# A change to a kernel

A Trainium2 kernel in raw Bass. Each change is traced through the code before it is run; then its result is given, and at the end why.

## The inputs

From the reference program:

~~~python
D_MODEL = 1024
BATCH = 1
SEQ = 1024
DEPTH = 1
HEAD_DIM = 64
N_HEADS = D_MODEL // HEAD_DIM
N_SB_HEADS = N_HEADS // 2
N_DSA_HEADS = N_HEADS - N_SB_HEADS
SB_WIDTH = N_SB_HEADS * HEAD_DIM
DSA_WIDTH = N_DSA_HEADS * HEAD_DIM
MIX_WIDTH = SB_WIDTH + DSA_WIDTH
KV_LORA = D_MODEL // 4
N_IDX_HEADS = 4
IDX_DIM = 64
TOPK_MAX = 256
Q_BLOCK = 128
D_FF = -(-8 * D_MODEL // (3 * 256)) * 256
RMS_EPS = 1e-6
IN_SIZES = (SB_WIDTH, SB_WIDTH, SB_WIDTH,
            DSA_WIDTH, KV_LORA,
            N_IDX_HEADS * IDX_DIM, IDX_DIM,
            N_IDX_HEADS)
IN_COLS = sum(IN_SIZES)
kernel_name = "hybrid_stickbreak_dsa_adaln_block"
_drawn_inputs = setup_inputs
def setup_inputs(seed: int = 0) -> dict:
    key = jax.random.key(seed)
    ks = jax.random.split(key, 20)
    nrm = lambda k, shape, s: jax.random.normal(k, shape, jnp.float32) * s
    gain = lambda k, shape: 1.0 + nrm(k, shape, 0.02)
    L, D = DEPTH, D_MODEL
    return {
        "x": nrm(ks[0], (BATCH, SEQ, D), 1.0),
        "c": nrm(ks[1], (BATCH, D), 1.0),
        "w_mod": nrm(ks[2], (L, D, 6 * D), 0.5 * D ** -0.5),
        "b_mod": nrm(ks[3], (L, 6 * D), 0.02),
        "norm1_gain": gain(ks[4], (L, D)),
        "norm2_gain": gain(ks[5], (L, D)),
        "w_in": nrm(ks[6], (L, D, IN_COLS), D ** -0.5),
        "kv_gain": gain(ks[7], (L, KV_LORA)),
        "w_uk": nrm(ks[8], (L, KV_LORA, HEAD_DIM), KV_LORA ** -0.5),
        "w_uv": nrm(ks[9], (L, KV_LORA, HEAD_DIM), KV_LORA ** -0.5),
        "sb_out_gain": gain(ks[10], (L, SB_WIDTH)),
        "dsa_out_gain": gain(ks[11], (L, DSA_WIDTH)),
        "w_o": nrm(ks[12], (L, MIX_WIDTH, D), MIX_WIDTH ** -0.5),
        "w_gate": nrm(ks[13], (L, D, D_FF), D ** -0.5),
        "w_up": nrm(ks[14], (L, D, D_FF), D ** -0.5),
        "w_down": nrm(ks[15], (L, D_FF, D), D_FF ** -0.5),
        "w_mod_final": nrm(ks[16], (D, 2 * D), 0.5 * D ** -0.5),
        "b_mod_final": nrm(ks[17], (2 * D,), 0.02),
        "final_gain": gain(ks[18], (D,)),
    }
def setup_inputs(seed=0):
    import zlib
    import numpy as np
    out = dict(_drawn_inputs(seed))
    spreads = {}
    factors = {'norm2_gain': 8.0,
     'kv_gain': 8.0,
     'sb_out_gain': 23.408,
     'dsa_out_gain': 24.233,
     'final_gain': 8.796,
     'b_mod_final': 2.94}
    for name, (base, spread) in spreads.items():
        noise = np.random.default_rng([zlib.crc32(name.encode()), seed]).standard_normal(out[name].shape)
        drawn = base * np.exp(spread * noise) if base else spread * noise
        out[name] = __import__('jax').numpy.asarray(drawn.astype(out[name].dtype))
    for name, factor in factors.items():
        out[name] = (out[name] * factor).astype(out[name].dtype)
    return out
~~~

## The kernel

This version passes the check below. Parts that the changes do not touch are left out, as marked.

~~~python
from contextlib import ExitStack
import concourse.bass as bass
from concourse import mybir
F32 = mybir.dt.float32
F32R = mybir.dt.float32r
I32 = mybir.dt.int32
ALU = mybir.AluOpType
ACT = mybir.ActivationFunctionType
AX = mybir.AxisListType
P = 128
SEQ = 1024
D = 1024
NT = SEQ // P
KD = D // P
HD = 64
NH = 8
NPAIR = NH // 2
# ... lines 18 to 24 left out
HALF = SEQ // 2
# ... lines 26 to 31 left out
R_BMOD, R_N1, R_N2, R_KV, R_SBG, R_DG, R_C, R_BF, R_FG = 0, 48, 56, 64, 66, 70, 74, 82, 98
# ... lines 33 to 36 left out
class Sems:
    def __init__(self, nc):
        self.nc, self.used = nc, []
    def sem(self, name):
        self.used.append(self.nc.alloc_semaphore(name=name))
        return self.used[-1]
# ... lines 43 to 46 left out
    def sems(self, name, n):
        return [self.sem(f"{name}{i}") for i in range(n)]
def sbuf(nc, ctx, name, shape, dt=F32):
    return ctx.enter_context(nc.sbuf_tensor(name, shape, dt))
def psum(nc, ctx, name, shape, dt=F32):
    return ctx.enter_context(nc.psum_tensor(name, shape, dt))
# ... lines 53 to 55 left out
def tile_products(pe, ps, wh, wl, xh, xl, halves=2):
# ... lines 57 to 63 left out
def phase0(nc, k, g, A, base, then):
    at = lambda name, shape, kb, dt=F32, more=0: nc.alloc_sbuf_tensor_at(name, shape, dt, offset=base + 1024 * kb + more)
    wm = [at("wm0", [P, KD, HALF], 80), at("wm1", [P, KD, HALF], 64)]
# ... lines 67 to 94 left out
    rs = k.sem("rstd1_ready")
# ... lines 96 to 116 left out
    def gpsimd(pool):
# ... lines 118 to 122 left out
        pool.affine_select(out=g.ident[:], in_=g.ident[:], compare_op=ALU.not_equal, fill=1.0,
                           base=0, pattern=[[-1, P]], channel_multiplier=1).then_inc(const_ready, 1)
        pool.affine_select(out=g.tneg_f[:], in_=g.tneg_f[:], compare_op=ALU.is_ge, fill=0.0,
                           base=0, pattern=[[-1, P]], channel_multiplier=1).then_inc(const_ready, 1)
# ... lines 127 to 234 left out
def phase1(nc, k, g, A, scr, before, load_first_head):
    with ExitStack() as ctx:
        lath = sbuf(nc, ctx, "lat_hi", [P, 2, SEQ], F32R)
        latl = sbuf(nc, ctx, "lat_lo", [P, 2, SEQ], F32R)
        raw = sbuf(nc, ctx, "win_raw", [P, 2, KD, P])
        wh = sbuf(nc, ctx, "win_hi", [P, 2, KD, P], F32R)
# ... lines 241 to 310 left out
        NF = 2 * 4
# ... lines 312 to 360 left out
        def first_products(pe, n):
            f, t = n // KD, n % KD
            x = slice(HALF * f, HALF * f + HALF)
            if n == 0:
                pe.wait_ge(before.mbs, 1)
                pe.wait_ge(wlo, 2)
            pe.wait_ge(before.los, n + 1)
            for j in range(2):
                for w, h in ((wh, g.hTh), (wh, g.hTl), (wl, g.hTh)):
                    last = pe.matmul(ps_p[:, j, x], w[:, j, t, :], h[:, t, x],
                                     start=(t == 0 and w is wh and h is g.hTh), stop=(t == KD - 1 and w is wl))
                if n == 2 * KD - 1:
                    last.then_inc(proj, 1)
# ... lines 374 to 427 left out
        def scalar(act):
# ... lines 429 to 489 left out
            for i in range(NT):
                act.activation(rl[:, 0, P * i:P * i + P], ps_s[:, 1, P * i:P * i + P], ACT.Copy,
                               scale=g.rkv[:, i:i + 1]).then_inc(kvt, 1)
# ... lines 493 to 515 left out
        def gpsimd(pool):
# ... lines 517 to 537 left out
            for i in range(NT):
# ... lines 539 to 543 left out
                pool.affine_select(out=s, in_=s, compare_op=ALU.is_ge, fill=-BIG if i < 2 else -3e38,
                                   base=0, pattern=[[-1, P]], channel_multiplier=1).then_inc(dgm, 1)
# ... lines 546 to 621 left out
        def vector(dve):
# ... lines 623 to 642 left out
            NB = NT - 2
# ... lines 644 to 715 left out
        p.first_loads, p.first_highs, p.first_lows, p.first_products = first_loads, first_highs, first_lows, first_products
# ... lines 717 to 721 left out
def attention_plan(heads, lead, extra, slots):
# ... lines 723 to 733 left out
    done_by = [max(n for n, u in enumerate(units) if u[0] == gr) + 1 for gr in range(nr // 4)]
    bank, follows, row_follows, last, used = {}, {}, {}, {}, {}
    for r in range(steps):
# ... lines 737 to 744 left out
        for x, e in enumerate(events):
# ... lines 746 to 749 left out
    return rows, units, of_step, end, done_by, bank, follows, row_follows
def attention(nc, k, g, A, scr, p1, base):
    NZ, LEAD, VSTEP = 3, 4, 3
    SBR, SBG, SBP = NH * NT, 2 * NH, NPAIR
    lag = lambda gr: 5 if upper(gr) else 3
    def extra(r, end):
        v = [("v", 2 * (r // NT) + x) for x in range(2)] if r < SBR and r % NT == VSTEP else []
        return v, [("s", gr) for gr in range(SBG, 2 * SBG) if end.get(gr, -99) + lag(gr) == r]
    rows, units, of_step, end, done_by, bank, follows, row_follows = attention_plan(2 * NH, LEAD, extra, NZ)
    NR, STEPS = len(rows), len(of_step)
    SBU = done_by[SBG - 1]
# ... lines 761 to 787 stand in the diff
        o = psum(nc, ctx, "ps_o", [P, HALF])
    loaded = k.sems("sb_loaded", 2)
    d_loaded = k.sems("d_loaded", 2)
    wo_loaded = k.sem("wo_loaded")
# ... lines 792 to 800 left out
    tt = k.sem("neg_logits_ready")
    ex = k.sem("probs_ready")
    td = k.sem("a_transposed")
    ahr = k.sem("aT_hi_ready")
    alr = k.sem("aT_lo_ready")
    vd = k.sem("o_added")
# ... lines 807 to 810 left out
    ohr = k.sem("oT_hi_ready")
    olr = k.sem("oT_lo_ready")
    wml = k.sems("wmc_loaded", 2)
# ... lines 814 to 821 left out
    nrm = k.sem("d_o_normalised")
    nrl = k.sem("d_o_last_normalised")
# ... lines 824 to 829 stand in the diff
    def left(n):
        gr, b = units[n]
# ... lines 832 to 842 left out
    def squares_added(n):
        return (2 * SBP - 2) * (n // (2 * SBP)) + max(0, n % (2 * SBP) - 2)
# ... lines 845 to 850 left out
    def load_head(sp, h):
        j, pair = h % 2, h // 2
        for dst, t0, parts in ((qh, 0, (0, 0)), (ql, 0, (1, 1)), (ks, 4, (0, 1)), (vt, 8, (0, 1))):
            for x in range(2):
                d = dst[j][HD * x:HD * x + HD]
                row = (2 * (t0 + pair) + parts[x]) * P + HD * j
                sp.dma_start(d if dst is vt else d.bitcast(F32), scr2[row:row + HD, :]).then_inc(loaded[j], 16)
    def sync(sp):
# ... lines 859 to 864 left out
        def load_mod(n):
# ... lines 866 to 869 left out
            sp.dma_start(wm[:, n % 2], A["w_mod"][0][P * t:P * t + P, col:col + HALF]).then_inc(wml[n % 2], 16)
# ... lines 871 to 873 left out
        for h in range(NH):
# ... lines 875 to 877 left out
            elif h == 1:
                sp.wait_ge(mul, SBR)
            else:
                sp.wait_ge(zr, NT * (h - 1))
            for x in range(2):
                row = (2 * (12 + h // 2) + x) * P + HD * j
                sp.dma_start(qs[j][HD * x:HD * x + HD].bitcast(F32), scr2[row:row + HD, :]).then_inc(d_loaded[j], 16)
            if h == 0:
                sp.wait_ge(z_rdy, SBR)
                sp.wait_ge(v_tr, 2 * NH)
            if h < 4:
                sp.dma_start(g.wo_raw[:, h], A["w_o"][0][P * h:P * h + P, :]).then_inc(wo_loaded, 16)
            if h == 1:
                sp.wait_ge(vd, SBU)
            if h >= 1:
# ... lines 893 to 898 stand in the diff
            if r < SBR:
                w = P * (rows[r][1] + 1)
                act.wait_ge(z_rdy, r + 1)
                if r >= NB:
                    act.wait_ge(mul, r - NB + 1)
                act.activation(bt[:, r % NB, 0:w], z[:, r % NZ, 0:w], ACT.Sigmoid).then_inc(btr, 1)
                act.wait_ge(btr, r + 1)
                act.activation(z[:, r % NZ, 0:w], z[:, r % NZ, 0:w], ACT.Sigmoid, scale=-1.0).then_inc(omr, 1)
            if r == SBR:
                act.preload_act_table_set("exp_and_others")
            if SBR < r <= NR:
# ... lines 910 to 912 left out
                act.wait_ge(tt, y - SBR + 1)
                act.activation(p, p, ACT.Exp, scale=-1.0, bias=nm[:, y - SBR:y - SBR + 1],
                               accum_out=sm[:, c:c + 1]).then_inc(ex, 1)
            if r < SBR and r % NT == VSTEP:
                h = r // NT
                for x in range(2):
                    act.wait_ge(v_tr, 2 * h + x + 1)
                    if h >= 2:
                        act.wait_ge(vd, done_by[2 * h - 3])
                    act.activation(vs[:, h % 2, 4 * x:4 * x + 4, :],
                                   place(("v", 2 * h + x)).rearrange("p (b d) -> p b d", b=4),
                                   ACT.Copy).then_inc(v_rdy, 1)
            for n in of_step[r]:
                s = slice(left(n), HALF)
                act.wait_ge(td, n + 1)
# ... lines 928 to 933 stand in the diff
                    act.wait_ge(od, gr)
                act.activation(tmp[:], o[HD:P], ACT.Copy).then_inc(tm, 1)
            for gr in normed(r, 0):
                d = gr - SBG
                lanes = slice(HD * (gr // 2 % 2), HD * (gr // 2 % 2) + HD)
# ... lines 939 to 941 left out
                act.activation(spr[lanes, upper(gr)], place(("s", gr))[lanes], ACT.Copy).then_inc(sc, 1)
            for gr in paired(r, 1):
                stage, pair, G, x, hi, lo = out_parts(gr)
                n = out_index(gr)
                if gr in LASTG:
                    act.wait_ge(nrl, LASTG.index(gr) + 1)
                elif stage:
                    act.wait_ge(nrm, n - 2 * SBP + 1)
                else:
                    act.wait_ge(od, gr + 1)
                act.activation(hi[:, pair, x], of[:, G], ACT.Copy).then_inc(ohr, 1)
            for gr in squared(r, 1):
                stage, pair, G, x, hi, lo = out_parts(gr)
                n = out_index(gr)
                if gr == LASTG[1]:
                    act.wait_ge(sql, 1)
# ... lines 958 to 963 stand in the diff
            pool.memset(pb[:, n, SEQ:SEQ + 1], 1.0).then_inc(cset, 1)
        pool.wait_ge(cset, 1 + NPB)
        added = 0
        def modulate(n):
# ... lines 968 to 971 left out
            pool.tensor_tensor(prod[:] if t else g.macc[c], wm[:, n % 2],
                               g.csil[:, t:t + 1].to_broadcast([P, HALF]), ALU.mult).then_inc(mpr, 1)
            if t:
                pool.wait_ge(mpr, n + 1)
                pool.tensor_tensor(g.macc[c], g.macc[c], prod[:], ALU.add).then_inc(mad, 1)
            return 1 if t else 0
        NM_ = KD * (8 - MODB)
        for r in range(STEPS):
            gr, y = r // 4, r - SBR
            if r < SBR:
                w = P * (rows[r][1] + 1)
                pool.wait_ge(scd, r + 1)
                if gr >= 2:
                    pool.wait_ge(td, done_by[gr - 2])
                pool.tensor_tensor(a[gr % 2][:, rows[r][1] % 4, 0:w], bt[:, r % NB, 0:w],
                                   pb[:, r % NPB, SEQ - w + 1:SEQ + 1], ALU.mult).then_inc(mul, 1)
            if y == 5:
                pool.wait_ge(vd, SBU)
                pool.tensor_copy(ones[:], g.ones[:]).then_inc(onr, 1)
# ... lines 991 to 993 left out
            for gr in normed(r, -1):
# ... lines 995 to 998 left out
                pool.tensor_copy(rsh[:], rs[:, 4 * d:4 * d + 4]).then_inc(rsp, 1)
                pool.wait_ge(rsp, 2 * d + 1)
                pool.tensor_tensor(rsl[:], rs[:, 4 * d:4 * d + 4], rsh[:].bitcast(F32), ALU.subtract).then_inc(rsp, 1)
                pool.wait_ge(rsp, 2 * d + 2)
                for x, part in enumerate((rsh[:].bitcast(F32), rsl[:])):
                    pool.tensor_tensor(dg[:, x], g.ident[:].unsqueeze(1).to_broadcast([P, 4, P]),
                                       part.unsqueeze(2).to_broadcast([P, 4, P]), ALU.mult).then_inc(dgr, 1)
            for gr in normed(r, 0):
                if gr % 4 >= 2 and gr not in LASTG:
                    pool.wait_ge(od, gr + 1)
                    pool.wait_ge(sc, gr - SBG + 1)
                    pool.tensor_tensor(of[:, upper(gr)], of[:, upper(gr)], spr[:, upper(gr)], ALU.mult).then_inc(nrm, 1)
            for gr in paired(r, 2):
# ... lines 1012 to 1015 left out
                pool.wait_ge(ohr, n + 1)
                pool.tensor_tensor(lo[:, pair, x], of[:, G], hi[:, pair, x].bitcast(F32), ALU.subtract).then_inc(olr, 1)
            for gr in squared(r, 2):
                stage, pair, G, x, hi, lo = out_parts(gr)
                n = out_index(gr)
                if pair and gr not in LASTG:
                    pool.wait_ge(sqr, n + 1)
                    pool.tensor_tensor(g.sqsum[:, stage, x], g.sqsum[:, stage, x], sq[:], ALU.add).then_inc(sqa, 1)
    def vector(dve):
        dve.wait_ge(cset, 1 + NPB)
        for r in range(STEPS):
            y, gr = r - SBR, r // 4
            if r < SBR:
# ... lines 1029 to 1032 left out
                dve.tensor_tensor_scan(pb[:, r % NPB, SEQ - w:SEQ][:, ::-1], z[:, r % NZ, 0:w][:, ::-1],
                                       zero[:].to_broadcast([P, w]), 1.0, ALU.mult, ALU.add).then_inc(scd, 1)
            elif r < NR:
                h, i = rows[y]
                w = P * (i + 1)
                if y == 0:
                    dve.wait_ge(mul, SBR)
                dve.wait_ge(zr, y + 1)
                dve.wait_ge(td, done_by[gr - 2])
                dve.tensor_tensor_reduce(a[gr % 2][:, i % 4, 0:w], z[:, r % NZ, 0:w], g.score[:, soff(i):soff(i + 1)],
                                         g.nslope[:, h:h + 1], 3e38, ALU.add, ALU.min,
                                         nm[:, y:y + 1]).then_inc(tt, 1)
            for n in of_step[r]:
                s = slice(left(n), HALF)
                dve.wait_ge(ahr, n + 1)
                dve.tensor_tensor(al[:, n % NA, s], place(("u", n))[:, s], ah[:, n % NA, s].bitcast(F32),
                                  ALU.subtract).then_inc(alr, 1)
            if y >= 5 and r % 4 == 1 and y // 4 <= SBG:
                d = y // 4 - 1
                dve.wait_ge(ex, 4 * d + 4)
                dve.reciprocal(rs[:, 4 * d:4 * d + 4], sm[:, 4 * d:4 * d + 4]).then_inc(rc, 1)
            for gr in ended(r, 1):
                lanes, G = slice(HD * (gr // 2 % 2), HD * (gr // 2 % 2) + HD), upper(gr)
                dve.wait_ge(tm, gr + 1)
                if gr >= 4:
                    dve.wait_ge(olr, out_index(gr) - 1)
                    dve.wait_ge(sqr, out_index(gr) - 1)
                dve.tensor_tensor(of[lanes, G], o[0:HD], tmp[:], ALU.add).then_inc(od, 1)
            for gr in normed(r, 0):
                if gr in LASTG:
                    dve.wait_ge(od, gr + 1)
                    dve.wait_ge(sc, gr - SBG + 1)
                    dve.tensor_tensor(of[:, upper(gr)], of[:, upper(gr)], spr[:, upper(gr)], ALU.mult).then_inc(nrl, 1)
            for gr in paired(r, 2):
                if gr in LASTG:
                    stage, pair, G, x, hi, lo = out_parts(gr)
                    dve.wait_ge(ohr, out_index(gr) + 1)
                    dve.tensor_tensor(lo[:, pair, x], of[:, G], hi[:, pair, x].bitcast(F32), ALU.subtract).then_inc(oll, 1)
            for gr in squared(r, 2):
                if gr in LASTG:
                    stage, pair, G, x, hi, lo = out_parts(gr)
                    dve.wait_ge(sqr, out_index(gr) + 1)
# ... lines 1075 to 1080 stand in the diff
                return
            kind, n = e
            if kind == "v":
# ... lines 1084 to 1086 left out
            else:
                pe.wait_ge(alr, n + 1)
        def logits(r):
            h, i = rows[r]
            w, j, y, stage = P * (i + 1), h % 2, r - SBR, r // SBR
# ... lines 1092 to 1100 left out
            if r >= NZ:
                if r - NZ < SBR:
                    pe.wait_ge(scd, r - NZ + 1)
                else:
                    pe.wait_ge(tt, y - NZ + 1)
# ... lines 1106 to 1123 left out
        for r in range(STEPS):
# ... lines 1125 to 1134 left out
            for n in of_step[r]:
# ... lines 1136 to 1143 left out
                last.then_inc(td, 1)
            for n in of_step[r - 1] if r >= 1 else ():
                gr, b = units[n]
                s = slice(left(n), HALF)
                pe.wait_ge(alr, n + 1)
# ... lines 1149 to 1153 left out
                v = vs[:, gr // 2 % 2, b] if gr < SBG else g.vd[:, b]
                for part in (ah, al):
                    last = pe.matmul(o[:, s], v, part[:, n % NA, s], start=(b == 0 and part is ah),
                                     stop=(b == 4 * upper(gr) + 3 and part is al), skip_group_check=True)
                last.then_inc(vd, 1)
            for gr in normed(r, 0):
                d = gr - SBG
                await_freed(follows["s", gr])
                pe.wait_ge(onr, 1)
                for x in range(2):
                    pe.wait_ge(dgr, 2 * d + x + 1)
# ... lines 1165 to 1180 stand in the diff
    yg = sbuf(nc, ctx, "y_gated", [P, 2, HALF])
    rc = sbuf(nc, ctx, "rstd_col", [P, 2 * NT])
    mb = sbuf(nc, ctx, "mb2", [P, 2 * KD])
    fa = nc.alloc_sbuf_tensor_at("mod_acc_final", [P, HALF], F32, offset=g.top - 16 * 1024)
    NFW = 4
# ... lines 1186 to 1195 stand in the diff
    var = k.sem("var_ready")
    rsd = k.sem("rstd_ready")
    mbs = k.sem("mod2_biased")
    gbr = k.sem("gates_ready")
    yam = k.sem("y_sb_summed")
    ybm = k.sem("y_d_summed")
    ysc = k.sem("y_sb_scaled")
# ... lines 1203 to 1208 left out
    fwl = k.sems("wmod_final_loaded", NFW)
    fmd = k.sem("mod_final_step")
    fmo = k.sem("mod_final_stored")
    NF, FY = 4 * KD, 8
    STEP_T = {(1, 10): 0, (0, 10): 1, (1, 11): 2, (0, 11): 3, (1, 12): 4, (0, 12): 5, (1, 13): 6, (0, 13): 7}
    AFTER_COPY = {11: (0,), 12: (1, 2), 13: (3, 4), 14: (5, 6), 15: (7,)}
    def final_steps(n):
# ... lines 1216 to 1230 stand in the diff
        def load_final(f):
            c, t = f // KD, f % KD
            if f >= NFW:
# ... lines 1234 to 1236 left out
            sp.dma_start(fw[:, f % NFW], A["w_mod_final"][P * t:P * t + P, half(c)]).then_inc(fwl[f % NFW], 16)
        for n in range(NY):
            for f in final_steps(n):
                load_final(f)
            if n == FY:
                sp.wait_ge(fmd, NF)
                sp.dma_start(modf[:, half(3)], fa[:]).then_inc(fmo, 16)
            if n == NY - LEAD - 1:
                then.first_raw(sp)
# ... lines 1246 to 1256 stand in the diff
                act.wait_ge(s2, i)
# ... lines 1258 to 1264 stand in the diff
            if n % 2 and n >= 3:
                squares((n - 3) // 2)
            for t in AFTER_COPY.get(n, ()):
# ... lines 1268 to 1272 left out
    def gpsimd(pool):
# ... lines 1274 to 1277 left out
        pool.tensor_scalar(g.rstd2[:, 0:4], g.ss2[:, 0:4], 1.0 / D, EPS, ALU.mult, ALU.add).then_inc(v2, 1)
        pool.wait_ge(v2, 1)
        pool.tensor_tensor(g.rstd2[:, 0:4], g.rstd2[:, 0:4], g.nhalf[:, 0:4], ALU.pow).then_inc(rs2, 1)
        def late_rstd(first, last, count):
            pool.wait_ge(s2, last)
            i = slice(first, last)
            pool.tensor_scalar(g.rstd2[:, i], g.ss2[:, i], 1.0 / D, EPS, ALU.mult, ALU.add).then_inc(v2, 1)
# ... lines 1285 to 1290 left out
        late_rstd(7, 8, 4)
        then.first_lows(pool, 2)
    def tensor(pe):
# ... lines 1294 to 1308 stand in the diff
        def y_d(n):
            i, c = n // 2, n % 2
            b = slice(P * i, P * i + P)
            if n >= ND4:
                pe.wait_ge(yfr, n - ND4 + 1)
            for parts in (("hh", "lh"), ("hl",)):
                for t in range(NPAIR):
# ... lines 1316 to 1323 stand in the diff
        def sums():
            for s in range(2):
                for i in range(NT):
                    c = NT * s + i
                    m = pe.matmul(ps_m[:, c:c + 1], g.sqsum[:, s, P * i:P * i + P], g.ones[:, 0:1],
                                  start=(c == 0), stop=True, skip_group_check=True)
            m.then_inc(sqm, 1)
        def columns():
            pe.wait_ge(var, 1)
            for n in range(2 * KD):
                c = 2 * NT + n
                m = pe.matmul(ps_m[:, c:c + 1], g.macc[2 + n // 4][:, P * (n % 4):P * (n % 4) + P],
                              g.ones[:, 0:1], start=False, stop=True, skip_group_check=True)
# ... lines 1337 to 1353 stand in the diff
            if n == 9:
                pe.wait_ge(gbr, 4)
            if (0, n) in STEP_T:
                then.transposes(pe, STEP_T[0, n])
            if n in (2, 5):
                pe.wait_ge(mbs, 1)
                if n == 5:
                    pe.wait_ge(gbr, 3)
# ... lines 1362 to 1371 stand in the diff
        def final_step(n):
            c, t = n // KD, n % KD
            dve.wait_ge(fwl[n % NFW], 16 * (n // NFW + 1))
            if t == 0:
                if c:
                    dve.wait_ge(fmo, 16 * c)
                ins = dve.tensor_scalar(fa[:], fw[:, n % NFW], g.csil[:, 0:1], None, ALU.mult)
            else:
                dve.wait_ge(fmd, n)
# ... lines 1381 to 1395 stand in the diff
            if n == 8:
                for x in range(4):
                    then.early_xhat(dve, x)
            dve.wait_ge(ysc, n + 1)
            dve.wait_ge(ybm, n + 1)
            dve.scalar_tensor_tensor(out=hf[:, n % 2], in0=ps_b[:, n % ND4], scalar=rc[:, NT + i:NT + i + 1],
                                     in1=us[:, n % 2], op0=ALU.mult, op1=ALU.add).then_inc(yfr, 1)
            if n == 1:
                dve.wait_ge(colm, 1)
                dve.tensor_tensor(mb[:], ps_m[:, 2 * NT:2 * NT + 2 * KD], g.cols[:, 24:40], ALU.add).then_inc(mbs, 1)
                dve.wait_ge(mbs, 1)
                dve.tensor_copy(g.b2[:], mb[:, 0:8]).then_inc(mbs, 1)
                dve.scalar_tensor_tensor(out=g.a2[:], in0=mb[:, 8:16], scalar=1.0, in1=g.cols[:, R_N2:R_N2 + 8],
                                         op0=ALU.add, op1=ALU.mult).then_inc(mbs, 1)
            if n in (3, 6):
                gate(2 + n // 6, g.g2, n // 6, ps_m)
            dve.wait_ge(yfr, n + 1)
            dve.tensor_tensor(yg[:, n % 2], hf[:, n % 2], g1[:, half(c)], ALU.mult).then_inc(ygr, 1)
# ... lines 1414 to 1417 left out
                final_step(f)
            if n in (11, 12, 13):
# ... lines 1420 to 1426 stand in the diff
SUMS = (P_S1, P_S2, P_S3, P_S4)
LOW_DVE = (P_S1, P_S2)
class FfnJobs:
    def __init__(self, matrices):
        self.order = [(m, x) for x in (P_A11, P_A12, P_S1, P_S2, P_S3, P_S4, P_A22) for m in range(2)]
        self.order += [(m, x) for m in range(2, matrices) for x in range(NPOS)]
        self.at = {job: q for q, job in enumerate(self.order)}
# ... lines 1434 to 1439 left out
def phase5(nc, k, g, A, out, modf, p4, then):
    NPR = NM // 2
    MATS = 2 * NPR
    LAST = MATS - 1
# ... lines 1444 to 1449 left out
    base, top, xoff = g.left, g.top, g.x1_offset
# ... lines 1451 to 1458 left out
    hh, hl = {}, {}
    hh[P_A11], hh[P_S1] = (interleaved(f"h2_b11_t1_hi{x}", 32, x, F32R) for x in range(2))
    hl[P_A11], hl[P_S1] = (interleaved(f"h2_b11_t1_lo{x}", 48, x, F32R) for x in range(2))
    hh[P_A12], hh[P_S3] = (interleaved(f"h2_b21_t3_hi{x}", 72, x, F32R) for x in range(2))
    hl[P_A12], hl[P_S3] = (interleaved(f"h2_b21_t3_lo{x}", 88, x, F32R) for x in range(2))
# ... lines 1464 to 1474 left out
    raw = [high(f"wgu_raw{x}", [P, KD, 2 * P], 104 - 8 * x) for x in range(2)]
# ... lines 1476 to 1496 left out
    tmp = high("down_part", [P, 2, HALF], 52)
    xw = high("x_gained", [P, 2, D], 104)
    bfin, afin = (mfin[:, 2 * x:2 * x + 2].rearrange("p a n -> p (a n)") for x in range(2))
    ps = g.ps
# ... lines 1501 to 1521 left out
    x1_out = k.sems("x1_spilled", 2)
# ... lines 1523 to 1540 left out
    dn_loaded = k.sems("dn_loaded", NRAW)
# ... lines 1542 to 1556 left out
    sq = k.sem("ssf_ready")
# ... lines 1558 to 1575 left out
    def part(m, x):
        t = 0 if x == P_A11 else 4
        return raw[m % 2][:, t:t + 4, P * (x == P_A22):P * (x == P_A22) + P]
    def entry(q):
        return q % NRAW
    w = [A[n][0].rearrange("(t p) n -> p t n", p=P) for n in ("w_gate", "w_up")]
    def issue_raw(sp, m):
# ... lines 1583 to 1589 stand in the diff
        sp.wait_ge(p4.x1r, 2 * i + 2)
        sp.dma_start(x1_s[i], g.x1[:, i]).then_inc(x1_out[i // 4], 16)
    def modulate(act, n):
        h, t = n // KD, n % KD
        dst = ((f_b11, f_t4), (f_t3, f_b22))[h][t // 4]
        if n == 0:
            act.wait_ge(p4.fmo, 64)
        act.wait_ge(tr, n + 1)
        act.activation(dst[t % 4 // 2][:, t % 2], ps[:, tbank(n)], ACT.Identity, bias=g.b2[:, t:t + 1],
                       scale=g.a2[:, t:t + 1]).then_inc(hfr, 1)
    def w_hi(act, m, x):
# ... lines 1601 to 1609 left out
        act.activation(sh[slot(m, x)][:], src, ACT.Copy).then_inc(whi, 1)
    def w_lo_pool(pool, m, x):
# ... lines 1612 to 1616 left out
        pool.tensor_tensor(sl[slot(m, x)][:], src, sh[slot(m, x)][:].bitcast(F32), ALU.subtract).then_inc(wlp, 1)
    def transposes(pe, n):
        h, t = n // KD, n % KD
        pe.wait_ge(xha if h else xhd, 4)
        if h:
            pe.wait_ge(hfr, max(KD, n - 3))
            pe.wait_ge(p4.yfr, p4.NY)
            pe.wait_ge(p4.ysc, p4.NY)
# ... lines 1625 to 1630 left out
    def early_xhat(dve, i):
        dve.wait_ge(p4.rs2, 1)
        dve.wait_ge(x1_out[0], 16 * 4)
        dve.tensor_scalar(g.x1[:, i], g.x1[:, i], g.rstd2[:, i:i + 1], None, ALU.mult).then_inc(xhd, 1)
    def late_xhat(act, i):
        act.wait_ge(p4.rs2, {4: 2, 5: 2, 6: 3, 7: 4}[i])
        if i == 4:
            act.wait_ge(p4.ybm, p4.NY)
        act.activation(xh[i // 2 - 2][:, i % 2], g.x1[:, i], ACT.Copy, scale=g.rstd2[:, i:i + 1]).then_inc(xha, 1)
    def split(dve, x, f, pc, full, at_):
# ... lines 1641 to 1643 left out
        dve.tensor_tensor(hl[x][pc][:], f[pc][:], hh[x][pc][:].bitcast(F32), ALU.subtract).then_inc(lod, 1)
# ... lines 1645 to 1715 left out
    def scalar(act):
# ... lines 1717 to 1774 left out
        for m in range(2, MATS):
            gate, more = m % 2 == 0, m < LAST
# ... lines 1777 to 1955 left out
    def vector(dve):
# ... lines 1957 to 1985 left out
        def w_lo(m, x):
            dve.wait_ge(whi, J.at[m, x] + 1)
            if x in SUMS:
                dve.wait_ge(sums, sums_through(m, {P_S1: P_S2, P_S2: P_S4}.get(x, x)))
            s = slot(m, x)
            src = sf[s][:] if x in SUMS else part(m, x)
            dve.tensor_tensor(sl[s][:], src, sh[s][:].bitcast(F32), ALU.subtract).then_inc(wld, 1)
# ... lines 1993 to 2089 left out
        for m in range(2, MATS):
            up, more, n = m % 2 == 1, m < LAST, m // 2
# ... lines 2092 to 2152 left out
        for q in range(4, NSTEP):
# ... lines 2154 to 2166 left out
            if q == B_P5 * NPR + NSLOT + 8:
                dve.wait_ge(bdone, B_P5 * NPR + NPR)
                dve.wait_ge(u2n, 4)
                for b in range(4):
                    dve.tensor_tensor(u4d[:, b], ps[:, 4 + b], u2d[:, b], ALU.add).then_inc(u4n, 1)
# ... lines 2172 to 2214 left out
def emit(nc, A, out):
    with ExitStack() as ctx:
        k = Sems(nc)
        scr = nc.dram_tensor("scr_qkv", [16, 2, P, SEQ], F32, kind="Internal").ap()
        modf = nc.dram_tensor("scr_mod_final", [P, 2 * D], F32, kind="Internal").ap()
        g = Names()
        g.ident = sbuf(nc, ctx, "ident", [P, P])
        g.ones = sbuf(nc, ctx, "ones", [P, P])
        g.nhalf = sbuf(nc, ctx, "nhalf", [P, NT])
        g.cols = sbuf(nc, ctx, "cols", [P, P])
# ... lines 2225 to 2229 left out
        with ExitStack() as co:
            co.enter_context(nc.sbuf_tensor("right_pad", [P, 40], F32, side="right"))
            g.top = nc.sbuf_top
# ... lines 2233 to 2238 stand in the diff
                g.qscale = sbuf(nc, c03, "qscale", [P, 16])
                g.nslope = sbuf(nc, c03, "nslope", [P, NH])
                g.a1 = sbuf(nc, c03, "a1", [P, KD])
# ... lines 2242 to 2247 left out
                g.vd = sbuf(nc, c03, "vd", [P, NT, P], F32R)
                base = nc.sbuf_base
                with ExitStack() as c01:
# ... lines 2251 to 2255 left out
                    p0 = phase0(nc, k, g, A, base, then)
                    p1 = phase1(nc, k, g, A, scr, p0, lambda sp: pa.load_head(sp, 0))
                    then.modulation_step = p1.modulation_step
                    then.first_loads, then.first_highs = p1.first_loads, p1.first_highs
                    then.first_lows, then.first_products = p1.first_lows, p1.first_products
                late = right("mod_acc_late", [P, 4, 512])
                g.macc = g.macc + [late[:, c] for c in range(4)]
                g.osb_hi = right("o_sbT_hi", [P, NPAIR, SEQ], F32R)
                g.osb_lo = right("o_sbT_lo", [P, NPAIR, SEQ], F32R)
                g.sqsum = right("o_sq_sum", [P, 2, SEQ])
                g.od_hi = right("o_dT_hi", [P, NPAIR, SEQ], F32R)
                g.od_lo = right("o_dT_lo", [P, NPAIR, SEQ], F32R)
                with ExitStack() as c:
# ... lines 2269 to 2274 stand in the diff
                    def _(sp):
                        p0.sync(sp)
                        p1.sync(sp)
# ... lines 2278 to 2294 left out
                    def _(dve):
                        p0.vector(dve)
                        p1.vector(dve)
# ... lines 2298 to 2304 stand in the diff
            then = Names()
            p4 = phase4(nc, co, k, g, A, modf, then)
            p5 = phase5(nc, k, g, A, out, modf, p4, then)
            with nc.Block() as block:
                @block.sync
                def _(sp):
                    p4.sync(sp)
                    p5.sync(sp)
                @block.scalar
                def _(act):
                    p4.scalar(act)
                    p5.scalar(act)
                @block.gpsimd
                def _(pool):
                    p4.gpsimd(pool)
                    p5.gpsimd(pool)
                @block.tensor
                def _(pe):
                    p4.tensor(pe)
# ... lines 2324 to 2347 left out
~~~

## The check

Each version is built for the chip and then run in the instruction-level simulator with its race detector on. The run must end, and the outputs must be finite and agree with the reference within bounds. A version can fail by a data race, a semaphore race, a deadlock, NaN or inf, wrong values, a read of memory that it has not written, or a refusal by the build. The simulator fills memory that was never written with NaN and refuses most reads of bytes that still belong to an earlier tile.

## Change 1, to the kernel above

~~~diff
--- before.py
+++ after.py
@@ -761,27 +761,29 @@
     NB, NPB, NA = 3, 2, 3
     KB = 1024
     at = lambda name, shape, kb, dt=F32, more=0: nc.alloc_sbuf_tensor_at(name, shape, dt, offset=base + KB * kb + more)
-    a = [at("a_rows0", [P, 4, SEQ], 0), at("a_rows1", [P, 4, HALF], 16)]
-    ah, al = at("aT_hi", [P, NA, HALF], 24, F32R), at("aT_lo", [P, NA, HALF], 30, F32R)
-    tmp = at("o_lo_part", [HD, HALF], 36)
-    of = at("o_full", [P, 2, HALF], 38)
-    sq = at("o_sq", [P, HALF], 42)
-    bt = at("beta", [P, NB, SEQ], 44)
-    vs = at("sb_v", [P, 2, NT, P], 56, F32R)
+    A0 = 4800
+    a = [at("a_rows0", [P, 4, SEQ], 0, more=A0), at("a_rows1", [P, 4, HALF], 16, more=A0)]
+    ah, al = at("aT_hi", [P, NA, HALF], 24, F32R, more=A0), at("aT_lo", [P, NA, HALF], 30, F32R, more=A0)
+    tmp = at("o_lo_part", [HD, HALF], 36, more=A0)
+    of = at("o_full", [P, 2, HALF], 38, more=A0)
+    sq = at("o_sq", [P, HALF], 42, more=A0)
+    bt = at("beta", [P, NB, SEQ], 44, more=A0)
+    vs = at("sb_v", [P, 2, NT, P], 105, F32R)
     qh, ql, ks = ([at(f"{name}{j}", [P, SEQ], 64 + 16 * j + 4 * x, F32R) for j in range(2)]
                   for x, name in enumerate(("sb_q_hi2", "sb_q_lo2", "sb_k_stack")))
     vt = [at(f"sb_vT_stack{j}", [P, SEQ], 76 + 16 * j) for j in range(2)]
     pb = at("stick_left", [P, NPB, SEQ + 1], 96)
     zero = at("scan_zero", [P, 1], 104, more=64)
-    nm, sm, rs = (at(name, [P, SBR], 44, more=256 * x) for x, name in enumerate(("neg_max", "prob_sum", "prob_rsum")))
-    qs = [at("d_q_stack0", [P, SEQ], 64, F32R), at("d_q_stack1", [P, SEQ], 45, F32R)]
-    prod = at("mod_prod_c", [P, HALF], 49)
-    spr = at("rsum_spread", [P, 2, HALF], 51)
-    dg = at("rsum_diag", [P, 2, 4, P], 55, F32R)
-    wm = at("wmod_c", [P, 2, HALF], 59)
-    ones = at("ones_rounded", [P, P], 63, F32R)
-    rsh = at("prob_rsum_hi", [P, 4], 63, F32R, more=512)
-    rsl = at("prob_rsum_lo", [P, 4], 63, more=544)
+    nm, sm = (at(name, [P, SBR], 4, more=256 * x) for x, name in enumerate(("neg_max", "prob_sum")))
+    rs = at("prob_rsum", [P, SBR], 44, more=A0)
+    qs = [at("d_q_stack0", [P, SEQ], 0, F32R), at("d_q_stack1", [P, SEQ], 45, F32R, more=A0)]
+    prod = at("mod_prod_c", [P, HALF], 49, more=A0)
+    spr = at("rsum_spread", [P, 2, HALF], 51, more=A0)
+    dg = at("rsum_diag", [P, 2, 4, P], 55, F32R, more=A0)
+    wm = at("wmod_c", [P, 2, HALF], 59, more=A0)
+    ones = at("ones_rounded", [P, P], 63, F32R, more=A0)
+    rsh = at("prob_rsum_hi", [P, 4], 63, F32R, more=A0 + 512)
+    rsl = at("prob_rsum_lo", [P, 4], 63, more=A0 + 544)
     with ExitStack() as ctx:
         z = psum(nc, ctx, "ps_z", [P, NZ, SEQ])
         tr = psum(nc, ctx, "ps_at", [P, HALF])
@@ -824,6 +826,47 @@
     oll = k.sem("oT_lo_last_ready")
     sql = k.sem("o_sq_last_added")
     LASTG = (2 * SBG - 2, 2 * SBG - 1)
+    whr = k.sem("wo_hi_ready")
+    wlr = k.sem("wo_lo_ready")
+    wod_loaded = k.sems("wo_d_loaded", NPAIR)
+    UPPER_TR, ALL_AV = done_by[LASTG[0]], done_by[LASTG[1]]
+    assert base + A0 == g.wo_hi_offset
+    wh = g.wo_hi = nc.alloc_sbuf_tensor_at("wo_hi", [P, KD, D], F32R, offset=g.wo_hi_offset)
+    wr_d = g.wo_raw_d = nc.alloc_sbuf_tensor_at("wo_raw_d", [P, NPAIR, D], F32, offset=g.x1_offset)
+    def y_bank(n):
+        return z[:, n // 2, HALF * (n % 2):HALF * (n % 2) + HALF]
+    def w_high(act, t):
+        if t < NPAIR:
+            act.wait_ge(td, UPPER_TR)
+            act.wait_ge(wo_loaded, 16 * NPAIR)
+            raw, c = g.wo_raw[:, t], R_SBG + t
+        else:
+            act.wait_ge(vd, ALL_AV)
+            act.wait_ge(wod_loaded[t - NPAIR], 16)
+            raw, c = wr_d[:, t - NPAIR], R_DG + t - NPAIR
+        act.activation(wh[:, t], raw, ACT.Copy, scale=g.cols[:, c:c + 1]).then_inc(whr, 1)
+    def w_low(dve, t):
+        c = R_SBG + t
+        dve.wait_ge(whr, t + 1)
+        dve.scalar_tensor_tensor(out=g.wo_lo[:, t], in0=g.wo_raw[:, t], scalar=g.cols[:, c:c + 1],
+                                 in1=wh[:, t].bitcast(F32), op0=ALU.mult, op1=ALU.subtract).then_inc(wlr, 1)
+    def first_products(pe, e):
+        if e == 0:
+            pe.wait_ge(tt, SBR)
+            pe.wait_ge(alr, UPPER_TR)
+            pe.wait_ge(ohr, 2 * SBP)
+            pe.wait_ge(olr, 2 * SBP)
+        for n in range(4):
+            b, x = slice(P * (n // 2), P * (n // 2) + P), slice(HALF * (n % 2), HALF * (n % 2) + HALF)
+            if 0 <= e < NPAIR:
+                if n == 0:
+                    pe.wait_ge(whr, e + 1)
+                for left in (g.osb_hi, g.osb_lo):
+                    pe.matmul(y_bank(n), left[:, e, b], wh[:, e, x], start=(e == 0 and left is g.osb_hi), stop=False)
+            if 0 < e <= NPAIR:
+                if n == 0:
+                    pe.wait_ge(wlr, e)
+                pe.matmul(y_bank(n), g.osb_hi[:, e - 1, b], g.wo_lo[:, e - 1, x], start=False, stop=(e == NPAIR))
     def place(e):
         kind, x = bank[e]
         return z[:, x, HALF:SEQ] if kind == "z" else tr[:]
@@ -893,6 +936,11 @@
                 for n in range(mods_ahead(h), mods_ahead(h + 1)):
                     load_mod(n)
         sp.wait_ge(wo_loaded, 16 * 4)
+        sp.wait_ge(tt, SBR)
+        for t in range(NPAIR):
+            sp.dma_start(wr_d[:, t], A["w_o"][0][P * (NPAIR + t):P * (NPAIR + t) + P, :]).then_inc(wod_loaded[t], 16)
+        for t in range(NPAIR):
+            sp.wait_ge(wod_loaded[t], 16)
     def scalar(act):
         act.preload_act_table_set("sigmoid_and_others")
         for r in range(STEPS):
@@ -928,6 +976,8 @@
                 if n >= NA:
                     act.wait_ge(vd, n - NA + 1)
                 act.activation(ah[:, n % NA, s], place(("u", n))[:, s], ACT.Copy).then_inc(ahr, 1)
+            if 0 <= r - NR < NPAIR:
+                w_high(act, r - NR)
             for gr in ended(r, 1):
                 act.wait_ge(vd, done_by[gr])
                 if gr >= 1:
@@ -958,6 +1008,8 @@
                 elif squares_added(n):
                     act.wait_ge(sqa, squares_added(n))
                 act.activation(sq[:] if pair else g.sqsum[:, stage, x], of[:, G], ACT.Square).then_inc(sqr, 1)
+            if NPAIR <= r - NR < 2 * NPAIR:
+                w_high(act, r - NR)
     def gpsimd(pool):
         pool.memset(zero[:], 0.0).then_inc(cset, 1)
         for n in range(NPB):
@@ -1075,6 +1127,8 @@
                     if gr == LASTG[0]:
                         dve.wait_ge(sqa, squares_added(2 * 2 * SBP - 1) - 1)
                     dve.tensor_tensor(g.sqsum[:, stage, x], g.sqsum[:, stage, x], sq[:], ALU.add).then_inc(sql, 1)
+            if 0 <= r - NR - 1 < NPAIR:
+                w_low(dve, r - NR - 1)
     def tensor(pe):
         def await_freed(e):
             if e is None:
@@ -1165,16 +1219,17 @@
                     last = pe.matmul(place(("s", gr)), ones[:], dg[:, x].rearrange("p b n -> p (b n)"),
                                      start=(x == 0), stop=(x == 1))
                 last.then_inc(sd, 1)
+            first_products(pe, r - NR - 1)
     p = Programs(sync, scalar, gpsimd, tensor, vector)
     p.load_head = load_head
     return p
 def phase4(nc, ctx, k, g, A, modf, then):
     half = lambda h: slice(HALF * h, HALF * h + HALF)
     NSB, ND4, LEAD = 4, 3, 3
-    wh = sbuf(nc, ctx, "wo_hi", [P, KD, D], F32R)
-    with ExitStack() as c:
-        wl_d = sbuf(nc, c, "wo_lo_d", [P, NPAIR, D], F32R)
-    wr_d = sbuf(nc, ctx, "wo_raw_d", [P, NPAIR, D])
+    assert nc.sbuf_base == g.wo_hi_offset
+    wh, wr_d = g.wo_hi, g.wo_raw_d
+    sbuf(nc, ctx, "wo_hi_space", [P, KD, D], F32R)
+    wl_d = sbuf(nc, ctx, "wo_lo_d", [P, NPAIR, D], F32R)
     g1 = sbuf(nc, ctx, "gate1", [P, D])
     us = sbuf(nc, ctx, "y_sb", [P, 2, HALF])
     hf = sbuf(nc, ctx, "y_full", [P, 2, HALF])
@@ -1186,10 +1241,8 @@
     fw = nc.alloc_sbuf_tensor_at("wmod_final", [P, NFW, HALF], F32, offset=g.top - 8 * 1024)
     ps_a, ps_b, ps_m = g.ps[:, 0:NSB], g.ps[:, NSB:NSB + ND4], g.ps[:, NSB + ND4]
     x_loaded = k.sems("x1_loaded", NT)
-    wod_loaded = k.sems("wo_d_loaded", NPAIR)
     bias_loaded = k.sem("gate_bias_loaded")
-    whr = k.sem("wo_hi_ready")
-    wlr = k.sem("wo_lo_ready")
+    wlr = k.sem("wo_lo_d_ready")
     sqm = k.sem("o_sq_summed")
     colm = k.sem("mod2_summed")
     gsm = k.sem("gates_summed")
@@ -1216,15 +1269,12 @@
         return range(NF * n // FY, NF * (n + 1) // FY) if n < FY else ()
     xb = A["x"][0].rearrange("(i p) d -> i p d", p=P)
     NY = 2 * NT
-    def w_raw(t):
-        return g.wo_raw[:, t] if t < NPAIR else wr_d[:, t - NPAIR]
     def w_lo(t):
         return g.wo_lo[:, t] if t < NPAIR else wl_d[:, t - NPAIR]
     def sync(sp):
         sp.dma_start(g1[:], A["b_mod"][0:1, 2 * D:3 * D].partition_broadcast(P)).then_inc(bias_loaded, 16)
         sp.dma_start(g.g2[:], A["b_mod"][0:1, 5 * D:6 * D].partition_broadcast(P)).then_inc(bias_loaded, 16)
-        for t in range(NPAIR):
-            sp.dma_start(wr_d[:, t], A["w_o"][0][P * (NPAIR + t):P * (NPAIR + t) + P, :]).then_inc(wod_loaded[t], 16)
+        sp.wait_ge(wlr, NPAIR)
         for i in range(NT):
             sp.dma_start(g.x1[:, i], xb[i]).then_inc(x_loaded[i], 16)
         sp.wait_ge(colm, 1)
@@ -1246,11 +1296,6 @@
             if n % 2:
                 then.spill(sp, n // 2)
     def scalar(act):
-        for t in range(KD):
-            if t >= NPAIR:
-                act.wait_ge(wod_loaded[t - NPAIR], 16)
-            c = (R_SBG if t < NPAIR else R_DG) + t % NPAIR
-            act.activation(wh[:, t], w_raw(t), ACT.Copy, scale=g.cols[:, c:c + 1]).then_inc(whr, 1)
         def squares(i):
             act.wait_ge(x1r, 2 * i + 2)
             if i >= 1:
@@ -1258,7 +1303,8 @@
             act.activation(g.sqsum[:, 0], g.x1[:, i], ACT.Square, accum_out=g.ss2[:, i:i + 1]).then_inc(s2, 1)
         act.wait_ge(rsd, 1)
         for n in range(NY):
-            act.wait_ge(yam, n + 1)
+            if n >= NSB:
+                act.wait_ge(yam, n - NSB + 1)
             if n >= 2:
                 act.wait_ge(yfr, n - 1)
             act.activation(us[:, n % 2], ps_a[:, n % NSB], ACT.Copy, scale=rc[:, n // 2:n // 2 + 1]).then_inc(ysc, 1)
@@ -1294,15 +1340,12 @@
         def y_sb(n):
             i, c = n // 2, n % 2
             b = slice(P * i, P * i + P)
-            if n >= NSB:
-                pe.wait_ge(ysc, n - NSB + 1)
+            pe.wait_ge(ysc, n - NSB + 1)
             for parts in (("hh", "lh"), ("hl",)):
                 for t in range(NPAIR):
                     for part in parts:
                         x = g.osb_lo if part == "lh" else g.osb_hi
                         w = w_lo(t) if part == "hl" else wh[:, t]
-                        if n < 2:
-                            pe.wait_ge(wlr if part == "hl" else whr, t + 1)
                         m = pe.matmul(ps_a[:, n % NSB], x[:, t, b], w[:, half(c)], start=(t == 0 and part == "hh"),
                                       stop=(t == NPAIR - 1 and part == "hl"))
             m.then_inc(yam, 1)
@@ -1316,8 +1359,8 @@
                     for part in parts:
                         x = g.od_lo if part == "lh" else g.od_hi
                         w = w_lo(NPAIR + t) if part == "hl" else wh[:, NPAIR + t]
-                        if n == 0:
-                            pe.wait_ge(wlr if part == "hl" else whr, NPAIR + t + 1)
+                        if n == 0 and part == "hl":
+                            pe.wait_ge(wlr, t + 1)
                         m = pe.matmul(ps_b[:, n % ND4], x[:, t, b], w[:, half(c)], start=(t == 0 and part == "hh"),
                                       stop=(t == NPAIR - 1 and part == "hl"))
             m.then_inc(ybm, 1)
@@ -1337,17 +1380,15 @@
             m.then_inc(colm, 1)
         def gates(c, ps):
             pe.matmul(ps, g.ones[:], g.macc[c], start=True, stop=True).then_inc(gsm, 1)
-        y_sb(0)
         sums()
-        y_sb(1)
-        gates(0, ps_b[:, 0])
-        gates(1, ps_b[:, 1])
-        y_sb(2)
-        columns()
-        pe.wait_ge(gbr, 2)
+        gates(0, ps_b[:, 1])
+        gates(1, ps_b[:, 2])
         for n in range(NY):
-            if n + LEAD < NY:
+            if NSB <= n + LEAD < NY:
                 y_sb(n + LEAD)
+            if n == 1:
+                columns()
+                pe.wait_ge(gbr, 2)
             if (1, n) in STEP_T:
                 then.transposes(pe, STEP_T[1, n])
             y_d(n)
@@ -1362,10 +1403,9 @@
                 gates(6 + n // 5, ps_m)
     def vector(dve):
         def w_low(t):
-            c = (R_SBG if t < NPAIR else R_DG) + t % NPAIR
-            dve.wait_ge(whr, t + 1)
-            dve.scalar_tensor_tensor(out=w_lo(t), in0=w_raw(t), scalar=g.cols[:, c:c + 1],
-                                     in1=wh[:, t].bitcast(F32), op0=ALU.mult, op1=ALU.subtract).then_inc(wlr, 1)
+            c = R_DG + t
+            dve.scalar_tensor_tensor(out=wl_d[:, t], in0=wr_d[:, t], scalar=g.cols[:, c:c + 1],
+                                     in1=wh[:, NPAIR + t].bitcast(F32), op0=ALU.mult, op1=ALU.subtract).then_inc(wlr, 1)
         def gate(n, x, c, ps):
             dve.wait_ge(gsm, n + 1)
             dve.tensor_tensor(x[:, half(c)], ps, x[:, half(c)], ALU.add).then_inc(gbr, 1)
@@ -1381,15 +1421,15 @@
                 ins = dve.scalar_tensor_tensor(out=fa[:], in0=fw[:, n % NFW], scalar=g.csil[:, t:t + 1],
                                                in1=fa[:], op0=ALU.mult, op1=ALU.add)
             ins.then_inc(fmd, 1)
-        for t in range(NPAIR):
-            w_low(t)
+        w_low(0)
+        w_low(1)
         dve.wait_ge(sqm, 1)
         dve.tensor_scalar(rc[:], ps_m[:, 0:2 * NT], 1.0 / (NH * HD), EPS, ALU.mult, ALU.add).then_inc(var, 1)
+        w_low(2)
+        w_low(3)
         dve.wait_ge(bias_loaded, 32)
-        gate(0, g1, 0, ps_b[:, 0])
-        gate(1, g1, 1, ps_b[:, 1])
-        for t in range(NPAIR, KD):
-            w_low(t)
+        gate(0, g1, 0, ps_b[:, 1])
+        gate(1, g1, 1, ps_b[:, 2])
         dve.wait_ge(rsd, 1)
         for n in range(NY):
             i, c = n // 2, n % 2
@@ -1420,7 +1460,7 @@
                 then.split(dve, n - 11)
     p = Programs(sync, scalar, gpsimd, tensor, vector)
     p.yam, p.yfr, p.ysc, p.x1r, p.s2, p.rs2, p.fmd, p.fmo, p.ybm = yam, yfr, ysc, x1r, s2, rs2, fmd, fmo, ybm
-    p.NY, p.NF = NY, NF
+    p.NY, p.NF, p.NSB = NY, NF, NSB
     return p
 P_A11, P_S1, P_A12, P_S2, P_S3, P_S4, P_A22 = range(7)
 NPOS = 7
@@ -1583,7 +1623,7 @@
         c = 2 * P * (m // 2)
         sp.dma_start(raw[m % 2][:], w[m % 2][:, :, c:c + 2 * P]).then_inc(raw_loaded[m % 2], 16)
     def first_raw(sp):
-        sp.wait_ge(p4.yam, p4.NY)
+        sp.wait_ge(p4.yam, p4.NY - p4.NSB)
         issue_raw(sp, 0)
         issue_raw(sp, 1)
     def spill(sp, i):
@@ -2233,6 +2273,7 @@
             right = lambda name, shape, dt=F32: co.enter_context(nc.sbuf_tensor(name, shape, dt, side="right"))
             early = right("mod_acc_early", [P, 4, 512])
             g.macc = [early[:, c] for c in range(4)]
+            early_base = nc.sbuf_base
             with ExitStack() as c03:
                 g.bigid = sbuf(nc, c03, "big_ident", [P, P], F32R)
                 g.tneg = sbuf(nc, c03, "tneg", [P, P], F32R)
@@ -2269,6 +2310,8 @@
                     g.wo_lo = c.enter_context(nc.sbuf_tensor("wo_lo_sb", [P, NPAIR, D], F32R, side="right"))
                 g.wo_raw = right("wo_raw_sb", [P, NPAIR, D])
                 assert base + 68 * 1024 <= nc.sbuf_top
+                g.x1_offset = early_base + 4 * D
+                g.wo_hi_offset = g.x1_offset + 4 * D * NT
                 pa = attention(nc, k, g, A, scr, p1, base)
                 with nc.Block() as block:
                     @block.sync
@@ -2298,7 +2341,7 @@
                         pa.vector(dve)
             k.release()
             g.g2 = sbuf(nc, co, "gate2", [P, D])
-            g.x1_offset = nc.sbuf_base
+            assert nc.sbuf_base == g.x1_offset
             g.x1 = sbuf(nc, co, "x1", [P, NT, D])
             g.left = nc.sbuf_base
             g.ps = psum(nc, co, "ps_out", [P, 8, HALF])
~~~

### Trace

1. The diff, in order.
- Attention buffers move up by `A0 = 4800`. `vs` goes to 105 KiB, `nm` and `sm` to 4 KiB, `qs[0]` to 0.
- New semaphores `whr`, `wlr`, `wod_loaded`, and new functions `w_high`, `w_low`, `first_products`. `wo_hi` and `wo_raw_d` are placed at fixed offsets, and `y_bank` uses z slots 0 and 1.
- `sync` loads the second half of `w_o` after `tt`.
- `scalar`, `vector` and `tensor` call the new functions after row NR.
- Phase 4 takes `wh` and `wr_d` from attention, gives `wl_d` its own space, and drops y_sb(0..3). The gates use `ps_b` 1 and 2, `columns` moves, and the `yam` counts drop by NSB.
- `first_raw` waits on `NY - NSB`. `emit` adds offsets and asserts.

2. Layout of the first 4800 bytes. `qs[0]` takes base+0..4096, and `nm` and `sm` take 4096..4608 (64 floats each). `a_rows0` starts at 4800. These are disjoint. `qs[0]` no longer shares `sb_q_hi2`, so its first load has fewer hazards. Its reload still has `sp.wait_ge(zr, NT * (h - 1))`.

3. Do the shifted buffers hit the stick-breaking operands? `bt` ends at 45056+4800+12288 = 62144, below `qh0` at 65536. `wm` is 65216..69312, so it overlaps `qh0`. `ones` is 69312..69824, and `rsl` ends at 69872, so these reach `ql0`. `wm` loads and the `ones` copy come after `vd >= SBU`, when the tensor engine has passed every stick-breaking logit. The Trainium skill states that matmuls complete in program order. Closed.

4. End of `rsl` against `wo_raw`. The printed assert guarantees only base+69632, while `rsl` ends at 69872, 240 bytes more. The printed right-side tensors are 160+8192+8192+32768+8192+32768+16384 = 106656 bytes, leaving about 106,100 of about 212,800. The printed left tensors are 1568 bytes, and `base + A0 == g.wo_hi_offset` makes base = early_base + 32064. That puts base near 33800, `rsl` near 103700, and leaves over 2 KiB. The left tensors of lines 2225 to 2229 are left out, though small ones fit.

5. `vs` at 107520..115712. The right side above `wo_raw` and the two `od` tensors starts at least 68+48 = 116 KiB from base, so `sqsum` and `osb` are clear. It can overlap `od`. An `od` write follows `nrm` or `nrl`, then `od`, `tm` and `vd` of a group past SBG, so all `vs` reads are over. Phase 1's use of those bytes is left out. The `vs` write waits on `v_tr`, which covers tensor-engine readers there.

6. `wr_d` at early_base+4096..20480 lies in the c03 tensors. `g.vd` is the last of them, ending at base, so it holds 27968..32064 and stays untouched. `nslope`, `big_ident` and `tneg` lie below 4096. What remains is the score and key class, last read by the logits and the reduce. `sp.wait_ge(tt, SBR)` covers both, since `tt` follows `zr`. Closed.

7. `wh` slot t is A0+4t KiB. Slots 0..3 are `a_rows0`, used by even groups, the last being 30. `w_high` waits on `td >= done_by[30]`, so its readers are done. Slots 4..7 are `a_rows1`, `ah` and the start of `al`. `vd >= ALL_AV` covers transposes and products, and through them the writers.

8. `w_low` writes `g.wo_lo`, allocated in a closed stack before `wo_raw`, so both share bytes. Output and `in0` are elementwise the same address. `whr >= t+1` ends the scalar read of raw t first. The weights are fp32 in SBUF, legal for both engines.

9. Deadlock near the end. NR = 128. `w_high(0)` is at r=128, `w_low(0)` at 129 and `first_products(0)` at 129, needing `whr` 1. At e=1 (r=130) the tensor engine needs `whr` 2, given at scalar r=129, and `wlr` 1 from vector r=129. At e=4 it needs `wlr` 4 from vector r=132. The scalar step's `vd` wait is met by tensor products issued before that step's `first_products`. No cycle shows. Negative e issues nothing.

10. PSUM in `first_products`. `y_bank(0..3)` are banks 0..3. z is six banks, so with `tr` and `o` it fills all eight and begins at 0, matching `ps_a`. `tt >= SBR` frees the rows. But `place` can return `z[:, x, HALF:SEQ]` for units or spreads, which for x = 0 or 1 is `y_bank` 1 or 3. Units through group 30 are covered by `alr >= UPPER_TR`. Group 31's units and the last "s" spreads come later. Their banks are chosen in lines 737 to 749, left out. A choice of z 0 or 1 would corrupt the sums; z 2 or `tr` would not. No printed line shows the bad choice.

11. Does every `wh` slot get written? `w_high(7)` needs r = 135, so STEPS must be at least 136. If group 31 ends at 131, its spread is at 134 and its squares at `squared(r, 2)` are at 138, giving at least 139. `len(of_step)` is left out, but this agrees.

12. Phase 4 counts. `yam` now first rises for y_sb(4). Scalar n=4 waits for 1, n=15 for 12, and `first_raw` for 16-4 = 12. y_sb(4) waits `ysc >= 1`, given by scalar n=0, which waits only for `rsd`. `rsd` needs `var`, which needs `sums`, issued first. No cycle.

13. Gates use banks 5 and 6, while y_d(0) uses bank 4. `pe.wait_ge(gbr, 2)` stands at n=1 before y_d(1) in bank 5. `columns` at n=1 precedes y_d(1), and vector reads `colm` after. `columns` uses start=False on columns that `sums` left with clear bits, since the first sum's start clears the bank; it overwrites.

14. Removed waits: `whr` in y_sb and y_d guarded `wh`, now written in the earlier block. The new `wlr` is waited by y_d(0) at t+1. x1 loads overwrite `wr_d` only after `wlr >= NPAIR`, its last reader. `wl_d` takes the bytes that phase 5 already expected of the old pair, so later overlays keep their distances.

15. Weighing. The riskiest access is `first_products` in z banks shared with late events, guarded by `tt`, `alr` and the unseen plan. SBUF aliases and counts all close on printed lines. The forecast is a pass, with remaining risk in wrong values or a race from that bank plan.

Verdict before the run: it passes the check (chance of passing: 70 in 100).

### Result

The version read memory that it had not written, or went out of bounds.

~~~text
RuntimeError: Attempt to read data for psum tensor ps_out (id: 9) accessed memory that's potentially conflicting with
  - ps_z (line 52, 
~~~

## Trying a fix

The message, cut after `line 52, `, refuses a read through `ps_out` (id 9) of bytes that still belong to `ps_z`; line 52 is on the `ps_z` side, in the helper `psum`. Change 1 makes `y_bank` return z slots 0 and 1, so `first_products` fills banks 0 to 3 as `ps_z`. Phase 4 drops `y_sb(0)` to `y_sb(3)`, yet its scalar loop reads `ps_a[:, n % NSB]`, part of `g.ps`, for n = 0..3. Nothing wrote those banks as `ps_out`. The `return z[...]` line sets it off. A repair needs one tensor for writer and reader. Reading through z in phase 4 would also serve, but allocating `ps_out` in attention over the closed z stack keeps every later product and read on one handle.

~~~diff
--- before.py
+++ after.py
@@ -789,4 +789,6 @@
         tr = psum(nc, ctx, "ps_at", [P, HALF])
         o = psum(nc, ctx, "ps_o", [P, HALF])
+    with ExitStack() as whole:
+        g.ps = psum(nc, whole, "ps_out", [P, 8, HALF])
     loaded = k.sems("sb_loaded", 2)
     d_loaded = k.sems("d_loaded", 2)
@@ -835,5 +837,5 @@
     wr_d = g.wo_raw_d = nc.alloc_sbuf_tensor_at("wo_raw_d", [P, NPAIR, D], F32, offset=g.x1_offset)
     def y_bank(n):
-        return z[:, n // 2, HALF * (n % 2):HALF * (n % 2) + HALF]
+        return g.ps[:, n]
     def w_high(act, t):
         if t < NPAIR:
@@ -2345,5 +2347,4 @@
             g.x1 = sbuf(nc, co, "x1", [P, NT, D])
             g.left = nc.sbuf_base
-            g.ps = psum(nc, co, "ps_out", [P, 8, HALF])
             then = Names()
             p4 = phase4(nc, co, k, g, A, modf, then)
~~~

Each first product with `start` writes a whole bank of 128 partitions by 512 floats as `ps_out`, so the four phase 4 reads find their own tensor. `ps_out` needs all eight banks, hence starts at bank 0 like z, and z is itself used after its stack closes. Counts and waits stay. The risks are a late event that `place` puts in z slot 0 or 1, and a later fault that the refused read hid, such as wrong values; a pass is likelier. Chance of passing: 80 in 100.

The patched version passed the check.

The run confirms that products and reads on one tensor satisfy the check. The patch only quiets the check: only the tensor that owns the bytes changes, while banks, matmuls and waits stay, and no overlap or part of change 1 is given up. That reading through z in phase 4 "would also serve" was not tested; the patched version was not run on a chip.

## Why change 1 failed

The deciding rule is the check's: most reads of bytes that still belong to an earlier tile are refused, and this one was. Before the change, phase 4's own `y_sb` wrote these banks through `ps_a`, the reader's tensor. The products and the phase 4 reads use the same banks, 0 to 3, so the naming would not harm a chip (not run).

On a chip. Only the checker objects to this; by the code and the pages no harm to the result on a chip follows (not run).

The trace in hindsight. Step 10 stopped short. It noted that "`y_bank(0..3)` are banks 0..3" and that z "begins at 0, matching `ps_a`", and took equal addresses as enough. Whether the reader used the writer's tensor was not asked. Step 12 followed scalar n=0 through its waits without asking who writes `ps_a` for n = 0..3 under `ps_out`. Step 15 was wrong to say that the SBUF aliases and counts "all close on printed lines": steps 4, 5 and 11 themselves rest partly on left-out lines. Its forecast of a pass was wrong too, and it named only wrong values or a race as the risk.

The printed code showed it: `y_bank` returned a slice of z on one side, and on the other `g.ps` was created after attention. The same diff carries SBUF data across by tensor, with `wh, wr_d = g.wo_hi, g.wo_raw_d`, while `wo_hi_space` only reserves the bytes. PSUM had no such hand-over.

The trace's other worry, a late event placed in z 0 or 1 by lines that are left out, concerns banks that the patched version uses at the same addresses. It passed, so the check found no such fault there; this settles nothing about a chip.

To carry over. When a change moves a producer into an earlier phase while its consumer stays behind, check that both use the same tensor object and not merely the same bytes, because this check refuses most reads of bytes that still belong to an earlier tensor.
